# A change to a kernel

A Trainium2 kernel in Tile for eight cores. Each change is traced through the code before it is run; then its result is given, and at the end why.

## The inputs

From the reference program:

~~~python
D_MODEL = 1024
BATCH = 1
SEQ = 256
DEPTH = 2
GRID_W = 64
HEAD_DIM = 64
A_HEADS = 8
A_KV_HEADS = 2
A_GROUPS = A_HEADS // A_KV_HEADS
Q_BLOCK = 128
ROPE_THETA = 10000.0
POOL_WINDOWS = (2, 4, 8, 16)
POOL_GROUP = 128
POOL_WIDTH = POOL_GROUP * len(POOL_WINDOWS)
C_HEADS = 8
NA_ROWS = 8
NA_COLS = 16
A_Q = A_HEADS * HEAD_DIM
A_KV = A_KV_HEADS * HEAD_DIM
C_W = C_HEADS * HEAD_DIM
N_BRANCH = 3
BRANCH_WIDTH = 512
IN_WIDTHS = (A_Q, A_KV, A_KV, POOL_WIDTH, C_W, C_W, C_W, N_BRANCH * D_MODEL)
D_IN = sum(IN_WIDTHS)
D_FF = 2816
CONV_W = 3
EPS = 1e-6
kernel_name = "hybrid_gated_axial_pool_natten_encoder"
_drawn_inputs = setup_float32
def setup_float32(seed: int = 0) -> dict:
    key = jax.random.key(0)
    ks = jax.random.split(key, 20)
    n = lambda k, shape, s: jax.random.normal(k, shape, jnp.float32) * s
    L, D = DEPTH, D_MODEL
    return {
        "x": n(ks[0], (BATCH, SEQ, D), 1.0),
        "norm_mix_pre": 1.0 + n(ks[1], (L, D), 0.1),
        "norm_mix_post": 1.0 + n(ks[2], (L, D), 0.1),
        "norm_ffn_pre": 1.0 + n(ks[3], (L, D), 0.1),
        "norm_ffn_post": 1.0 + n(ks[4], (L, D), 0.1),
        "w_in": n(ks[5], (L, D, D_IN), D ** -0.5),
        "b_gate": n(ks[6], (L, N_BRANCH * D), 0.1),
        "qk_norm_q": 1.0 + n(ks[7], (L, HEAD_DIM), 0.1),
        "qk_norm_k": 1.0 + n(ks[8], (L, HEAD_DIM), 0.1),
        "w_pool": n(ks[9], (L, len(POOL_WINDOWS), POOL_GROUP, POOL_GROUP), POOL_GROUP ** -0.5),
        "pool_scale": 1.0 + n(ks[10], (L, POOL_WIDTH), 0.1),
        "rpb": n(ks[11], (L, C_HEADS, 2 * NA_ROWS - 1, 2 * NA_COLS - 1), 0.5),
        "w_branch": n(ks[12], (L, N_BRANCH, BRANCH_WIDTH, D), BRANCH_WIDTH ** -0.5),
        "w_out": n(ks[13], (L, D, D), D ** -0.5),
        "w_up": n(ks[14], (L, D, 2 * D_FF), D ** -0.5),
        "conv_w": n(ks[15], (L, CONV_W, 2 * D_FF), CONV_W ** -0.5),
        "conv_b": n(ks[16], (L, 2 * D_FF), 0.01),
        "w_down": n(ks[17], (L, D_FF, D), D_FF ** -0.5),
    }
def setup_float32(seed=0):
    import zlib
    import numpy as np
    out = dict(_drawn_inputs(seed))
    spreads = {}
    factors = {'qk_norm_q': 4.442, 'qk_norm_k': 4.386, 'conv_b': 4.959}
    for name, (base, spread) in spreads.items():
        noise = np.random.default_rng([zlib.crc32(name.encode()), seed]).standard_normal(out[name].shape)
        drawn = base * np.exp(spread * noise) if base else spread * noise
        out[name] = __import__('jax').numpy.asarray(drawn.astype(out[name].dtype))
    for name, factor in factors.items():
        out[name] = (out[name] * factor).astype(out[name].dtype)
    return out
def setup_inputs():
    return {k: jnp.asarray(v).astype(jnp.bfloat16) for k, v in setup_float32(0).items()}
~~~

## The kernel

This version passes the check below. Parts that the changes do not touch are left out, as marked.

~~~python
import numpy as np
import ml_dtypes
from concourse import mybir
import concourse.bass as bass
A = mybir.ActivationFunctionType
O = mybir.AluOpType
AX = mybir.AxisListType
BF = mybir.dt.bfloat16
F32 = mybir.dt.float32
ALL = ("core_a", "core_b", "hbm")
GROUPS = [list(range(8))]
EPS = 1e-6
# ... lines 13 to 24 left out
def _const_tables():
    cols = []
    pos = 0
    def add(name, arr):
# ... lines 29 to 33 left out
        cols.append(full)
    p = np.arange(128)
    add("ident", np.eye(128))
# ... lines 37 to 39 left out
    add("flip", flip)
    swp = np.zeros((128, 128))
    swp[p ^ 16, p] = 1
    add("swp", swp)
# ... lines 44 to 48 left out
    add("selp", sel)
    selr = np.zeros((128, 128))
    selr[rows % 16 < 4] = 1.0 / 1024
    add("selr", selr)
# ... lines 53 to 55 left out
    add("selc", selc)
# ... lines 57 to 60 left out
    add("m01", ok.astype(np.float32))
    add("mneg", np.where(ok, 0.0, NEG))
# ... lines 63 to 68 left out
    hi = np.arange(4).astype(np.float32)[None] * freq[:, None]
    lo = np.arange(64).astype(np.float32)[None] * freq[:, None]
    bh, bl = (b == 0)[:, None], (b == 1)[:, None]
    rope = np.concatenate(
        [
            np.where(bh, np.cos(hi), 0.0) * sc,
            np.where(bl, np.cos(lo), 0.0) * sc,
            np.where(bh, np.sin(hi), 0.0) * sg * sc,
            np.where(bl, np.sin(lo), 0.0) * sg * sc,
# ... lines 78 to 82 left out
    for r in range(8):
        w = (2, 4, 8, 16)[r // 2]
        tt = (r % 2) * 128 + np.arange(128)
        lo = np.clip(tt - w // 2, 0, 256)
        hi = np.clip(tt + w - w // 2, 0, 256)
        M = ((s[:, None] >= lo) & (s[:, None] < hi)) / (hi - lo)[None] - (s[:, None] == tt[None])
        mg[r] = M.reshape(2, 128, 128).transpose(1, 0, 2)
    return cb, rope, mg.astype(ml_dtypes.bfloat16)
def kernel(tc, ins, outs):
    nc = tc.nc
    out = outs[0]
    V, S, G, T = nc.vector, nc.scalar, nc.gpsimd, nc.tensor
# ... lines 95 to 101 left out
    with ExitStack() as es:
# ... lines 103 to 120 left out
        def ld(out, in_, depth=3):
# ... lines 122 to 127 left out
            big.append(d)
            return d
        ss_r = []
        for l in range(L):
            ss_r.append(sb.tile([128, 256], BF, name=f"ss_r{l}"))
# ... lines 133 to 138 left out
        fx_r = sb.tile([128, 8, 256], BF, name="fx_r")
        fs_r = sb.tile([128, 256], BF, name="fs_r")
        fo_r = [sb.tile([128, 8, 65], F32, name=f"fo_r{t}") for t in range(2)]
# ... lines 142 to 152 left out
        def ldq(out, in_):
            loadq.append(lambda: ld(out, in_))
# ... lines 155 to 159 left out
        def new_win(l):
            win.append(sb.tile([128, 8, 896], BF, name=f"win{l}", tag="win"))
# ... lines 162 to 193 left out
        def load_wup(l):
            wup.append([sb.tile([128, 8, 352], BF, name=f"wup{l}{h}", tag=f"wup{h}") for h in range(2)])
# ... lines 196 to 204 left out
        def load_wdn(l):
            wdp.append(sb.tile([128, 8, 256], BF, name=f"wdp{l}", tag="wdp"))
            wdt.append(sb.tile([96, 8, 128], BF, name=f"wdt{l}", tag="wdt"))
# ... lines 208 to 229 left out
        gfb = sb.tile([128, 128], BF, name="gfb")
# ... lines 231 to 240 left out
        G.dma_start(out=vra[0:16], in_=ins["norm_mix_pre"].rearrange("l (k c) -> (l k) c", k=8))
        for vi, nm in enumerate(("qk_norm_q", "qk_norm_k")):
            G.dma_start(out=vra[16:18, 64 * vi : 64 * vi + 64], in_=ins[nm][:, :])
        vrp = sb.tile([8, 128], BF, name="vrp")
        G.dma_start(out=vrb[0:16], in_=ins["norm_ffn_pre"].rearrange("l (k c) -> (l k) c", k=8))
        G.dma_start(out=vrb[16:18], in_=ins["norm_mix_post"][:, :])
        G.dma_start(out=vrb[18:20], in_=ins["norm_ffn_post"][:, :])
        G.dma_start(out=vrp[:], in_=ins["pool_scale"].rearrange("l (g c) -> (l g) c", g=4))
        def load_small():
            q = G
# ... lines 251 to 268 left out
        def pump(n, after=None):
            for i in range(n):
                f = loadq.pop(0)
                if i == 0 and after is not None:
                    gate[0] = after
                f()
        new_win(0)
        load_win(0, 0, 2)
        pump(2)
# ... lines 278 to 280 left out
        pump(2)
        load_braw(0, nc.sync)
        load_win(0, 4, 7)
        pump(4)
# ... lines 285 to 288 left out
        pump(len(loadq))
# ... lines 290 to 292 left out
        def fill(n):
            p = ps()
            for i in range(n):
                T.matmul(p[:], zz[:, 0:128], zz[:], start=True, stop=True)
        fill(5)
# ... lines 298 to 310 left out
        xb = sb.tile([128, 8, 256], BF, name="xb")
        x32 = sb.tile([128, 8, 256], F32, name="x32")
        xg = sb.tile([128, 8, 256], BF, name="xg")
        xf = sb.tile([128, 8, 256], BF, name="xf")
        rmg = sb.tile([128, 8, 256], BF, name="rmg", tag="rmg")
# ... lines 316 to 328 left out
        def T32(nm, **k):
            return tmp.tile([128, 256], F32, name=nm, **k)
        def gpre(l, k):
            return va[:, 8 * l + k : 8 * l + k + 1]
        def gffn(l, k):
            return vb[:, 8 * l + k : 8 * l + k + 1]
        def hold(i):
            return pp.tile([128, 512], F32, name=f"hold{i}", tag=f"hold{i}", bufs=1)
        def rope_tables(l, e):
# ... lines 338 to 340 left out
            for i in range(2):
                o = 68 * i
                e.tensor_tensor(
# ... lines 344 to 346 left out
                    O.add,
                )
        biasm = [sb.tile([128, 2, 256], BF, name=f"biasm{l}") for l in range(L)]
        def make_bias(l, e):
            for t in range(2):
# ... lines 352 to 355 left out
                e.tensor_tensor(
                    v3(biasm[l]), v3(biasm[l]), C("mneg").unsqueeze(1).broadcast_to([128, 4, 64]), O.add
# ... lines 358 to 363 left out
        def make_diag(l, e, a, b):
            if a == 0:
                dg.append(sb.tile([128, 18, 128], BF, name=f"dg{l}", tag="dg"))
# ... lines 367 to 372 left out
        def fuse_pool(l):
# ... lines 374 to 383 left out
            def finish():
# ... lines 385 to 387 left out
                S.copy(wfp[l][:].rearrange("p a b -> p (a b)"), pf[:])
            return finish
        def rstd_col():
            c = tmp.tile([128, 2], F32, name="rcol", bufs=2)
            S.activation(c[:], msc[:], A.Ln, bias=epsc[:])
            S.activation(c[:], c[:], A.Exp, scale=-0.5)
            return c
        def diag(out, c, e):
            for t in range(2):
                if e is S:
                    S.activation(out[:, t], ident, A.Copy, scale=c[:, t : t + 1])
# ... lines 399 to 408 left out
        def ecol(e):
            ec = tmp.tile([128, 2], F32, name="ec")
            V.tensor_scalar(ec[:], msc[:], EPS, EPS * EPS, O.mult, O.add)
            return diag(tmp.tile([128, 2, 128], BF, name="ed"), ec, e)
        sscr = tmp.tile([128, 1024], BF, name="sscr", tag="ot0")
        whl = sb.tile([128, 2, 8, 128], BF, name="whl", tag="rmg")
        for t in range(2):
            S.activation(sscr[:], xn[:, t], A.Square, accum_out=msc[:, t : t + 1])
        pts = [ps(BF), ps(BF)]
        def xtr(t, ks):
            for k in ks:
# ... lines 420 to 424 left out
        xtr(0, range(8))
        ptv = ps(BF)
        T.transpose(ptv[:, 0:32], vra[:, :], C("ident", 0, 32)[:, 0:32])
        xtr(1, range(8))
        fill(2)
        V.tensor_copy(va[:], ptv[:, 0:32])
        for h in range(4):
            V.tensor_copy(
                xb[:, 2 * h : 2 * h + 2].rearrange("p a b -> p (a b)"),
                pts[h // 2][:, 512 * (h % 2) : 512 * (h % 2) + 512],
            )
        def whi(k, e):
            if e is V:
                V.tensor_scalar(whl[:, 0, k], win[0][:, k, 0:128], gpre(0, k), None, O.mult)
            else:
                S.activation(whl[:, 0, k], win[0][:, k, 0:128], A.Copy, scale=gpre(0, k))
        for k in range(8):
            whi(k, S)
        for k in range(8):
            V.scalar_tensor_tensor(
                whl[:, 1, k], win[0][:, k, 0:128], gpre(0, k), whl[:, 0, k], O.mult, O.subtract
            )
        V.tensor_scalar(msc[:], msc[:], 1.0 / 1024, None, O.mult)
        ed0 = ecol(V)
        S.copy(swp32[:], C("swp"))
        for k in (0, 1, 2, 3):
            S.activation(xg[:, k], xb[:, k], A.Copy, scale=gpre(0, k))
        G.tensor_scalar(xg[:, 6], xb[:, 6], gpre(0, 6), None, O.mult)
        def rope0():
            gsp = ps()
            T.matmul(gsp[:, 0:2], swp32[:], va[:, 16:18], start=True, stop=True)
            return gsp
        def late_vectors():
            vps2 = ps(BF)
            T.transpose(vps2[:, 0:32], vrb[:, :], C("ident", 0, 32)[:, 0:32])
            T.transpose(vps2[:, 32:40], vrp[:, :], C("ident", 0, 8)[:, 0:8])
            for j in range(3):
                src = cv[:, j : 256 : 2] if j < 2 else cv[:, 256:352]
                n = 128 if j < 2 else 96
                T.transpose(vps2[0:n, 40 + 16 * j : 56 + 16 * j], src, C("ident", 0, 16)[:, 0:16])
            for t in range(2):
                T.transpose(vps2[:, 128 + 128 * t : 256 + 128 * t], xno[:, t], ident)
            return vps2
        def late_vectors1(vps2):
            S.copy(lvs[:, 0:72], vps2[:, 0:72])
            S.copy(lvs[0:96, 72:88], vps2[0:96, 72:88])
            S.copy(xown[:], vps2[:, 128:384])
        def late_vectors2(e):
            e.tensor_scalar(hb[:], vb[:, 20:26], 0.5, None, O.mult)
            e.tensor_scalar(hpm[:], vb[:, 16:18], 0.5, None, O.mult)
            e.tensor_tensor(gsq[:], vb[:, 16:20], vb[:, 16:20], O.mult)
            e.tensor_tensor(gfm[:], hpm[:], vb[:, 26:28], O.mult)
            e.tensor_tensor(gfg[:], vb[:, 18:19], vb[:, 28:29], O.mult)
            o = CB["selp"][0]
            for i, c in enumerate((0, 1, 2)):
                e.tensor_scalar(selw[:, i], cb[:, o + 16 : o + 32], gsq[:, c : c + 1], None, O.mult)
                e.tensor_tensor(selw[:, i], selw[:, i], cb[:, o : o + 16], O.add)
        selx = lambda: cb[:, CB["selp"][0] + 32 : CB["selp"][0] + 48]
        es.enter_context(nc.allow_low_precision("bf16")) if hasattr(nc, "allow_low_precision") else None
        allbufs = ys_r[:1] + yp_r[:1] + mg_r[:1] + ss_r + ac_r[0] + [mx_r, fg_r, fx_r, fs_r] + fo_r
        cc = es.enter_context(
            tc.collective(replica_groups=GROUPS, shared_outs=[b[:] for b in allbufs], sems=25)
        )
        sems = list(cc.sems)
        def bcast(dst, src, pattern="R p f -> S p R f"):
            sem = sems.pop(0)
            inc = cc.remote_dma_broadcast_einops(dst, src, remote_sem=sem, repeat=pattern)
# ... lines 492 to 498 stand in the diff
            sq = tmp.tile([128, 256], BF, name="sqmix")
            S.activation(sq[:], p[:, 0:256], A.Square, scale=scale_sq)
            p2 = ps()
            T.matmul(p2[0:16, 0:256], selx(), xm[:], start=True, stop=False)
            T.matmul(p2[0:16, 0:256], sel, sq[:], start=False, stop=True)
            pss = tmp.tile([16, 256], BF, name="pss")
            last = S.copy(pss[:], p2[0:16, 0:256])
            pay = tmp.tile([128, 256], BF, name="pay", bufs=2)
            V.tensor_scalar(pay[:], p[:, 0:256], gcol, None, O.mult)
            bcast(ssdst[:], pss[:], "R p f -> S (R p) f")
            bcast(xdst[:], pay[:])
            return pay, last
        def stats(ssr, e, mid=None):
            pr, prc = ps(), ps()
            for t in range(2):
                T.matmul(
                    prc[:, 3 * t : 3 + 3 * t], ssr[:, t * 128 : t * 128 + 128], C("selc"), start=True, stop=True
                )
            T.matmul(pr[:, 0:256], C("selr"), ssr[:], start=True, stop=True)
            pc = prc[:, 0:6].rearrange("p (t i) -> p t i", t=2)
            rc = tmp.tile([128, 2], F32, name="rc", bufs=2)
            S.activation(rc[:], pc[:, :, 0], A.Ln, bias=epsc[:])
            lr = T32("lr")
            S.activation(lr[:], pr[:, 0:256], A.Ln, bias=epsc[:])
            S.activation(rc[:], rc[:], A.Exp, scale=-0.5)
            a = tmp.tile([128, 2], F32, name="cha")
            V.tensor_tensor(a[:], pc[:, :, 1], rc[:], O.mult)
            V.tensor_tensor(a[:], a[:], pc[:, :, 2], O.add)
            e.tensor_tensor(a[:], a[:], rc[:], O.mult)
            e.tensor_tensor(msc[:], msc[:], a[:], O.add)
            r = T32("r")
            S.activation(r[:], lr[:], A.Exp, scale=-0.5)
            if mid is not None:
                mid()
            return r, rc, rstd_col()
        def xup(k, mix, r, old, new, e, t=None):
            if t is None:
                t = T32("xt0" if e is V else "xt1", bufs=2)
                e.tensor_tensor(t[:], mix[:, k], r[:], O.mult)
            e.tensor_tensor(new[:, k], old[:, k], t[:], O.add)
        def own_up(pay, r):
            t = T32("xt0", bufs=2)
            V.tensor_tensor(t[:], pay[:], r[:], O.mult)
            V.tensor_tensor(xown[:], xown[:], t[:], O.add)
        xa = {}
        RORD = list(range(8))
        for l in range(L):
            w = win[l]
            def wq(k, a, b):
                return w[:, k, a:b]
            t1s, sqa, u, sw, ff = T32("t1s"), tmp.tile([128, 256], BF, name="sqa"), T32("u"), T32("sw"), T32("ff")
            vu = tmp.tile([128, 2, 256], BF, name="vu")
            qc = tmp.tile([64, 256], BF, name="qc")
            kc = tmp.tile([64, 256], BF, name="kc")
            qa = tmp.tile([64, 256], F32, name="qa")
            ka = tmp.tile([64, 256], F32, name="ka")
            gps = [None] * 3
            vps = hold(2 if l == 0 else 0)
            def vmm(src, vp_, t):
                for k in range(8):
                    T.matmul(
                        vp_[:, t * 256 : t * 256 + 256],
                        src[:, k, t * 128 : t * 128 + 128],
                        wq(k, 256, 512),
                        start=(k == 0),
                        stop=(k == 7),
                    )
            def vev(t):
                if l == 0:
                    S.activation(vu[:, t], vps[:, t * 256 : t * 256 + 256], A.Copy, scale=rxc[:, t : t + 1])
                else:
                    S.activation(vbs[:, t], vps[:, t * 256 : t * 256 + 256], A.Copy, scale=rcx[:, t : t + 1])
                    S.activation(vu[:, t], vap[:, t * 256 : t * 256 + 256], A.Copy, scale=rxc[:, t : t + 1])
            def vadd(t):
                G.tensor_tensor(vu[:, t], vu[:, t], vbs[:, t], O.add)
            def gmm(n, ks):
                if gps[n] is None:
                    gps[n] = hold(n)
                for k in ks:
                    T.matmul(
                        gps[n][:, 0:256],
                        wq(k, 512 + 128 * n, 640 + 128 * n),
                        xg[:, k],
                        start=(k == 0),
                        stop=(k == 7),
                    )
            def gsl(ks):
                for k in ks:
                    gmm(0, [k])
                    gmm(1, [k])
            t2p = hold(1)
            if l == 0:
                t1 = ps()
                for i in range(2):
                    for k in range(8):
                        T.matmul(
                            t1[:, 0:256], whl[:, i, k], xb[:, k], start=(i == 0 and k == 0), stop=(i == 1 and k == 7)
                        )
                    if i == 0:
                        gsp = rope0()
                ed = ed0
                V.tensor_copy(gsw[:], gsp[:, 0:2])
                rope_tables(0, V)
                S.copy(t1s[:], t1[:, 0:256])
                S.activation(sqa[:], t1[:, 0:256], A.Square)
                rxc = rstd_col()
                d32 = col_diag(rxc, G)
                make_bias(0, G)
            else:
                tb = ps()
                r, rc, rxc = stats(fs_r, G)
                for k in range(8):
                    T.matmul(tb[:, 0:256], wq(k, 0, 128), fg_r[:, k], start=(k == 0), stop=(k == 7))
                vmm(fg_r, vps, 0)
                vbs = tmp.tile([128, 2, 256], BF, name="vbs")
                rcx = tmp.tile([128, 2], F32, name="rcx")
                V.tensor_tensor(t1s[:], tb[:, 0:256], r[:], O.mult)
                V.tensor_tensor(t1s[:], t1s[:], xa["t1"][:], O.add)
                S.activation(sqa[:], t1s[:], A.Square)
                for k in range(7):
                    G.tensor_tensor(rmg[:, k], fg_r[:, k], r[:], O.mult)
                ed = ecol(V)
                V.tensor_tensor(rcx[:], rc[:], rxc[:], O.mult)
                d32 = col_diag(rxc, S)
            swp, fps = ps(), ps()
            T.matmul(swp[:, 0:256], swp32[:], t1s[:], start=True, stop=True)
            T.matmul(fps[:, 0:256], blk64[:], sqa[:], start=True, stop=False)
            for t in range(2):
                T.matmul(fps[:, t * 128 : t * 128 + 128], one[:], ed[:, t], start=False, stop=(t == 1))
            S.activation(ff[:], fps[:, 0:256], A.Ln)
            S.activation(ff[:], ff[:], A.Exp, scale=-0.5)
            V.tensor_tensor(u[:], t1s[:], ropet[l][:, 0:256], O.mult)
            if l == 0:
                for k in (4, 5):
                    V.tensor_scalar(xg[:, k], xb[:, k], gpre(0, k), None, O.mult)
                lv = late_vectors()
            V.tensor_tensor(sw[:], swp[:, 0:256], ropet[l][:, 256:512], O.mult)
            V.tensor_tensor(u[:], u[:], sw[:], O.add)
            if l == 0:
                V.tensor_scalar(xg[:, 7], xb[:, 7], gpre(0, 7), None, O.mult)
            rxp = rowb(d32)
            rx = T32("rx")
            S.copy(rx[:], rxp[:, 0:256])
            for k in range(8):
                T.matmul(
                    t2p[:, 0:256], wq(k, 128, 256), (xg if l == 0 else fg_r)[:, k], start=(k == 0), stop=(k == 7)
                )
            V.tensor_tensor(qa[:], u[0:64], ff[0:64], O.mult)
            V.tensor_tensor(ka[:], u[64:128], ff[64:128], O.mult)
            if l == 1:
# ... lines 649 to 656 stand in the diff
                for k in range(2):
                    G.tensor_scalar(xf[:, k], xb[:, k], gffn(0, k), None, O.mult)
            nms = [tmp.tile([128, 2], F32, name=f"nm{br}") for br in range(2)]
            Ps = [tmp.tile([128, 2, 256], BF, name=f"P{br}") for br in range(2)]
            sms = [tmp.tile([128, 2], F32, name=f"sm{br}") for br in range(2)]
            rss = [tmp.tile([128, 2], F32, name=f"rs{br}") for br in range(2)]
            Ds = [tmp.tile([128, 2, 128], BF, name=f"D{br}") for br in range(2)]
            PTs = [tmp.tile([128, 2, 256], BF, name=f"PT{br}") for br in range(2)]
            sps, pts2 = [None, None], [None, None]
            def smax(br, t):
                V.tensor_reduce(nms[br][:, t : t + 1], sps[br][t][:, 0:256], AX.X, O.max, negate=True)
            def expo(br, t):
                S.activation(
                    Ps[br][:, t],
                    sps[br][t][:, 0:256],
                    A.Exp,
                    bias=nms[br][:, t : t + 1],
                    accum_out=sms[br][:, t : t + 1],
                )
            def dmat(br, t):
                V.reciprocal(rss[br][:, t : t + 1], sms[br][:, t : t + 1])
                V.tensor_scalar(Ds[br][:, t], ident, rss[br][:, t : t + 1], None, O.mult)
            def ptmm(br, t):
                if t == 0:
                    pts2[br] = [ps(), ps()]
                for kt in range(2):
                    T.matmul(
                        pts2[br][t][:, kt * 128 : kt * 128 + 128],
                        Ps[br][:, t, kt * 128 : kt * 128 + 128],
                        Ds[br][:, t],
                        start=True,
                        stop=True,
                    )
            def ptcp(br, t):
                o = PTs[br][:, :, t * 128 : t * 128 + 128]
                i = pts2[br][t][:, 0:256].rearrange("p (a b) -> p a b", a=2)
                if t:
                    S.copy(o, i)
                else:
                    V.tensor_copy(o, i)
            def pvmm(br, yp):
                lo = 64 - 64 * br
                for kt in range(2):
                    T.matmul(
                        yp[lo : lo + 64, 256:512], vu[:, kt, lo : lo + 64], PTs[br][:, kt], start=(kt == 0), stop=(kt == 1)
                    )
            K8, KA, KB = range(8), range(4), range(4, 8)
            ypay = tmp.tile([128, 256], BF, name="ypay")
            dpay = tmp.tile([128, 128], BF, name="dpay")
            th = tmp.tile([128, 3, 256], BF, name="th")
            sps[1] = [ps(), ps()]
            for t in range(2):
                T.matmul(sps[1][t][:, 0:256], qa[:, t * 128 : t * 128 + 128], ka[:], start=True, stop=True)
            if l == 1:
                vmm(fg_r, vps, 1)
                t2s = T32("t2s")
                V.tensor_tensor(t2s[:], t2p[:, 0:256], r[:], O.mult)
                V.tensor_tensor(t2s[:], t2s[:], xa["t2"][:], O.add)
            else:
                t2s = t2p
                vmm(xg, vps, 0)
            smax(1, 0)
            expo(1, 0)
            smax(1, 1)
            expo(1, 1)
            V.scalar_tensor_tensor(qc[:], t2s[0:64, 0:256], 0.125, rx[0:64, 0:256], O.mult, O.mult)
            V.tensor_tensor(kc[:], t2s[64:128, 0:256], rx[64:128, 0:256], O.mult)
            sps[0] = [ps(), ps()]
            for t in range(2):
                o = sps[0][t][:, 0:256]
                T.matmul(o, C("flip"), biasm[l][:, t], start=True, stop=False)
                T.matmul(o, qc[:, t * 128 : t * 128 + 128], kc[:], start=False, stop=True)
# ... lines 729 to 736 stand in the diff
                vmm(xg, vps, 1)
            else:
                fill(1)
            smax(0, 0)
            expo(0, 0)
            dmat(1, 1)
            ptmm(1, 1)
            smax(0, 1)
            expo(0, 1)
            if l == 0:
# ... lines 747 to 798 stand in the diff
                for k in range(4, 8):
                    V.tensor_scalar(xf[:, k], xb[:, k], gffn(0, k), None, O.mult)
            za, zb, zc = ps(), ps(), ps()
            for g in range(4):
                T.matmul(
                    zb[:, 0:256].rearrange("p (a t) -> p a t", a=2),
                    wfp[l][:, g],
                    yp_r[l][:, 2 * g : 2 * g + 2],
                    start=(g == 0),
                    stop=(g == 3),
                )
            for rr in range(8):
# ... lines 811 to 829 stand in the diff
                    wk = (
                        wup[l][h][:, k, j:256:2] if j < 2 else wup[l][h][:, k, 256:352]
                    )
                    T.matmul(
                        bank[0:n, (1 - h) * 256 : (1 - h) * 256 + 256],
                        wk,
                        src[:, k],
                        start=((split or h == 1) and k == KORD[0]),
                        stop=((split or h == 0) and k == KORD[-1]),
                    )
            def upa(j, h, ks=KORD):
                if len(ups) == j:
                    ups.append(hold(j))
                upmm(ups[j], j, h, xf, False, ks)
            def uev(j):
                n = 128 if j < 2 else 96
                ua = tmp.tile([128, 2, 256], BF, name=f"ua{j}")
# ... lines 847 to 858 stand in the diff
                upa(1, 1)
# ... lines 860 to 874 stand in the diff
                load_win(1, 0, 7)
                load_win(1, 7, 10)
                load_branch(1)
                load_wo(1)
                pump(11, e3)
                load_braw(1, nc.sync)
                nc.sync.dma_start(out=gfb[:], in_=ins["norm_ffn_post"][1:2, :].broadcast_to([128, 128]))
# ... lines 882 to 892 stand in the diff
                upmm(ubk[j, h], j, h, fg_r, True)
            ubs, cps = {}, {}
            tts = {}
            def ubev(j, h):
                n = 128 if j < 2 else 96
                s = 1 - h
                tt = tmp.tile([128, 256], BF, name="tt", bufs=4)
                V.tensor_tensor(tt[0:n], ubk[j, h][0:n, s * 256 : s * 256 + 256], r[0:n], O.mult)
                V.tensor_tensor(tt[0:n], tt[0:n], uas[j][0:n, s], O.add)
                tts[j, h] = tt
            def ubfin(j, h):
                n = 128 if j < 2 else 96
                s = 1 - h
                V.tensor_tensor(ubt[j % 2][0:n, s, 1:257], tts[j, h][0:n], rfb[0:n], O.mult)
                ubs[j] = ubt[j % 2]
            def conv(j, h):
                n = 128 if j < 2 else 96
                cp = ps()
                for wi in range(3):
                    T.matmul(
                        cp[0:n, 0:256],
                        dg[l][0:n, (h * 3 + j) * 3 + wi, 0:n],
                        ubs[j][0:n, 1 - h, wi : wi + 256],
                        start=(wi == 0),
                        stop=(wi == 2),
                    )
                cps[j, h] = cp
            def gact(j):
                n = 128 if j < 2 else 96
                ge = tmp.tile([128, 256], BF, name="ge", bufs=2)
                S.activation(ge[0:n], cps[j, 1][0:n, 0:256], A.Gelu_apprx_tanh, bias=ccol(l, 1, j, 3))
                act = tmp.tile([128, 256], BF, name="act", bufs=2)
                ai = V.scalar_tensor_tensor(act[0:n], cps[j, 0][0:n, 0:256], ccol(l, 0, j, 3), ge[0:n], O.add, O.mult)
                bcast(ac_r[l][j][:], act[0:n])
                return ai
            def xs(ks, e):
                for k in ks:
                    xup(k, mx_r, r, old, new, e)
            def xgc(ks):
                if l == 0:
                    for k in ks:
                        S.activation(xg[:, k], x32[:, k], A.Copy, scale=gpre(1, k))
            upb(0, 1)
# ... lines 936 to 941 stand in the diff
            S.copy(rfb[:], rfp[:, 0:256])
            S.preload_act_table_set(GEL)
            ubev(0, 0)
            xs((7, 6, 5, 4), G)
            ubfin(0, 1)
            ubfin(0, 0)
            ubev(1, 1)
            upb(1, 0)
            conv(0, 1)
            conv(0, 0)
            ubfin(1, 1)
# ... lines 953 to 959 stand in the diff
            conv(1, 0)
            xs((3, 2), G)
            xgc((7, 6))
            upb(2, 1)
            ubev(2, 1)
            ubfin(2, 1)
            upb(2, 0)
# ... lines 967 to 978 stand in the diff
            if l == 0:
                own_up(pay, r)
                w1 = win[1]
                fp = ps()
                def dmm(j):
                    for rr in range(8):
                        T.matmul(
                            fp[:, 0:256],
                            wdn(j, rr),
                            ac_r[l][j][:, rr],
                            start=(j == 0 and rr == 0),
                            stop=(j == 2 and rr == 7),
# ... lines 991 to 1008 stand in the diff
                    for k in range(8):
                        T.matmul(
                            vap[:, t * 256 : t * 256 + 256],
                            xg[:, k, t * 128 : t * 128 + 128],
                            w1[:, k, 256:512],
                            start=(k == 0),
                            stop=(k == 7),
                        )
                make_bias(1, V)
            else:
# ... lines 1019 to 1025 stand in the diff
                                fp[t][:, 0:128],
                                ac_r[l][j][:, rr, t * 128 : t * 128 + 128],
                                wdn(j, rr),
# ... lines 1029 to 1040 stand in the diff
                    for k in range(8):
                        T.transpose(pt[:, k * 128 : k * 128 + 128], xb[:, k, t * 128 : t * 128 + 128], ident)
                    if t:
# ... lines 1044 to 1060 stand in the diff
~~~

## The check

Each version is built for the chip and then run in the instruction-level simulator with its race detector on. The run must end, and the outputs must be finite and agree with the reference within bounds. A version can fail by a data race, a semaphore race, a deadlock, NaN or inf, wrong values, a read of memory that it has not written, or a refusal by the build. The simulator fills memory that was never written with NaN and refuses most reads of bytes that still belong to an earlier tile. Tile gives a tile its slot at its first write; tiles of one tag take their slots in the order in which the code first writes them, while other ready work may be reordered; a deadlock over slots is found when the kernel is built.

## Change 1, to the kernel above

~~~diff
--- before.py
+++ after.py
@@ -492,7 +492,7 @@
             cc.wait_inc(sem, inc, acquire=[dst])
         def send_post(p, scale_sq, gcol, g2, sel, ssdst, xdst):
             payg = tmp.tile([128, 256], BF, name="payg")
-            V.tensor_scalar(payg[:], p[:, 0:256], g2, None, O.mult)
+            S.activation(payg[:], p[:, 0:256], A.Copy, scale=g2)
             bcast(fg_r[:], payg[:])
             xm = tmp.tile([128, 256], BF, name="xm")
             V.scalar_tensor_tensor(xm[:], p[:, 0:256], gcol, xown[:], O.mult, O.mult)
@@ -649,8 +649,10 @@
                 vev(0)
                 vadd(0)
                 G.tensor_tensor(rmg[:, 7], fg_r[:, 7], r[:], O.mult)
-                for k in range(4):
-                    G.tensor_tensor(xg[:, k], xg[:, k], rmg[:, k], O.add)
+                def xgadd(ks):
+                    for k in ks:
+                        G.tensor_tensor(xg[:, k], xg[:, k], rmg[:, k], O.add)
+                xgadd((0, 1))
             else:
                 late_vectors1(lv)
                 late_vectors2(G)
@@ -729,8 +731,7 @@
             vev(0 if l == 0 else 1)
             if l == 1:
                 vadd(1)
-                for k in range(4, 8):
-                    G.tensor_tensor(xg[:, k], xg[:, k], rmg[:, k], O.add)
+                xgadd((2, 3))
             dmat(1, 0)
             ptmm(1, 0)
             if l == 0:
@@ -747,52 +748,56 @@
                 vev(1)
             ptcp(1, 0)
             ptcp(1, 1)
+            dmat(0, 0)
+            ptmm(0, 0)
+            dmat(0, 1)
+            ptmm(0, 1)
+            ptcp(0, 0)
             ypd = ps()
             for t in range(2):
                 T.matmul(ypd[:, 0:128], vu[:, t, 128:256], mgt[:, t], start=(t == 0), stop=(t == 1))
-            dmat(0, 0)
-            ptmm(0, 0)
             V.tensor_copy(dpay[:], ypd[:, 0:128])
             bcast(yp_r[l][:], dpay[:])
-            dmat(0, 1)
-            ptmm(0, 1)
             pvmm(1, ypd)
-            fill(1)
-            ptcp(0, 0)
+            gmm(0, KA)
             ptcp(0, 1)
             S.copy(ypay[0:64], ypd[0:64, 256:512])
             bcast(ys_r[l][0:64], ypay[0:64])
             pvmm(0, ypd)
             e1 = V.tensor_copy(ypay[64:128], ypd[64:128, 256:512])
             bcast(ys_r[l][64:128], ypay[64:128])
-            pump(4, e1)
+            pump(4 if l == 0 else 6, e1)
             S.preload_act_table_set(GEL)
             def gfin(n):
                 gt = T32("gt", bufs=2)
                 V.tensor_tensor(gt[:], gps[n][:, 0:256], rx[:], O.mult)
                 S.activation(th[:, n], gt[:], A.Tanh, bias=hb[:, 3 * l + n : 3 * l + n + 1], scale=0.5)
+            if l == 1:
+                for q in (2, 3):
+                    V.tensor_tensor(
+                        xg[:, 2 * q : 2 * q + 2], xg[:, 2 * q : 2 * q + 2], rmg[:, 2 * q : 2 * q + 2], O.add
+                    )
             fuse2 = fuse_pool(l)
             if l == 0:
-                for k in range(4, 8):
-                    V.tensor_scalar(xf[:, k], xb[:, k], gffn(0, k), None, O.mult)
                 for k in (2, 3):
                     G.tensor_scalar(xf[:, k], xb[:, k], gffn(0, k), None, O.mult)
                 rope_tables(1, G)
             else:
                 for k in (7, 6, 5, 4, 3):
                     xup(k, fx_r, r, x32, x32, G)
-                xup(0, fx_r, r, x32, x32, V)
-            gmm(1, K8)
+            gmm(1, KA)
+            gmm(0, KB)
+            gfin(0)
+            gmm(1, KB)
+            fuse2()
             gfin(1)
-            gmm(0, K8)
-            fuse2()
-            gfin(0)
             gmm(2, K8)
             if l == 1:
-                xup(1, fx_r, r, x32, x32, V)
+                xup(0, fx_r, r, x32, x32, V)
             gfin(2)
             if l == 1:
-                for k in (7, 6, 0, 5):
+                xup(1, fx_r, r, x32, x32, V)
+                for k in (7, 6, 5, 0, 4, 1, 3):
                     S.activation(xf[:, k], x32[:, k], A.Copy, scale=gffn(1, k))
             S.preload_act_table_set(NLE)
             if l == 0:
@@ -811,19 +816,21 @@
                 T.matmul(za[:, 0:256], wbac[l][0:64, rr], ys_r[l][0:64, rr], start=(rr == 0), stop=(rr == 7))
             for rr in range(8):
                 T.matmul(zc[:, 0:256], wbac[l][64:128, rr], ys_r[l][64:128, rr], start=(rr == 0), stop=(rr == 7))
-            ms = []
-            for n, z in ((1, zb), (0, za), (2, zc)):
-                m = T32(f"m{n}")
-                V.scalar_tensor_tensor(m[:], th[:, n], 1.0, z[:, 0:256], O.add, O.mult)
-                ms.append(m)
-                if n == 0:
-                    V.tensor_tensor(ms[0][:], ms[0][:], ms[1][:], O.add)
+            ms = [T32(f"m{n}") for n in range(3)]
+            zs = (za, zb, zc)
+            def mz(n):
+                V.scalar_tensor_tensor(ms[n][:], th[:, n], 1.0, zs[n][:, 0:256], O.add, O.mult)
+            mz(1)
+            mz(0)
+            mz(2)
+            V.tensor_tensor(ms[0][:], ms[0][:], ms[1][:], O.add)
             mpay = tmp.tile([128, 256], BF, name="mpay")
             e2 = V.tensor_tensor(mpay[:], ms[0][:], ms[2][:], O.add)
             bcast(mg_r[l][:], mpay[:])
-            pump(2, e2)
+            if l == 0:
+                pump(2, e2)
             ups, uas, ubk = [], [], {}
-            KORD = (7, 6, 0, 5, 1, 4, 3, 2)
+            KORD = (7, 6, 5, 0, 4, 1, 3, 2)
             def upmm(bank, j, h, src, split=False, ks=KORD):
                 n = 128 if j < 2 else 96
                 for k in ks:
@@ -847,12 +854,14 @@
                 S.copy(ua[0:n].rearrange("p a b -> p (a b)"), ups[j][0:n])
                 uas.append(ua)
             if l == 0:
+                for k in range(4, 8):
+                    V.tensor_scalar(xf[:, k], xb[:, k], gffn(0, k), None, O.mult)
                 make_diag(0, V, 0, 9)
                 make_diag(0, G, 9, 18)
             else:
                 xup(2, fx_r, r, x32, x32, V)
                 own_up(pay, r)
-                for k in (1, 4, 3, 2):
+                for k in (2,):
                     S.activation(xf[:, k], x32[:, k], A.Copy, scale=gffn(1, k))
             if l == 0:
                 upa(0, 1)
@@ -860,15 +869,17 @@
                 upa(2, 1)
             else:
                 for j in range(3):
-                    upa(j, 1, KORD[:4])
+                    upa(j, 1, KORD[:5])
+                for j in range(2):
+                    upa(j, 1, KORD[5:])
             mp = ps()
             for rr in range(8):
                 T.matmul(mp[:, 0:256], wo[l][:, rr], mg_r[l][:, rr], start=(rr == 0), stop=(rr == 7))
             if l == 0:
                 fill(3)
             else:
-                for j in range(2):
-                    upa(j, 1, KORD[4:])
+                upa(2, 1, KORD[5:])
+                upa(0, 0, KORD[:5])
             pay, e3 = send_post(mp, 0.5, hpm[:, l : l + 1], gfm[:, l : l + 1], selw[:, l], ss_r[l], mx_r)
             if l == 0:
                 new_win(1)
@@ -882,11 +893,11 @@
             else:
                 pump(3, e3)
                 make_diag(1, V, 0, 18)
-                upa(2, 1, KORD[4:])
-            upa(0, 0)
+            upa(0, 0, KORD if l == 0 else KORD[5:])
             uev(0)
-            upa(1, 0)
-            r, rc, rfc = stats(ss_r[l], V, lambda: uev(1))
+            if l == 1:
+                upa(1, 0)
+            r, rc, rfc = stats(ss_r[l], V, (lambda: uev(1)) if l == 1 else None)
             old, new = (xb, x32) if l == 0 else (x32, xb)
             def upb(j, h):
                 ubk[j, h] = ps() if h else hold(j)
@@ -936,6 +947,9 @@
             upb(0, 0)
             d32 = col_diag(rfc, V)
             ubev(0, 1)
+            if l == 0:
+                upa(1, 0)
+                uev(1)
             upb(1, 1)
             rfp = rowb(d32)
             rfb = tmp.tile([128, 256], BF, name="rfb")
@@ -953,7 +967,7 @@
             ubev(1, 0)
             ubfin(1, 0)
             gact(0)
-            xs((0,), V)
+            xs((0, 1), V)
             upa(2, 0)
             uev(2)
             conv(1, 1)
@@ -967,12 +981,11 @@
             ubev(2, 0)
             ubfin(2, 0)
             gact(1)
-            xgc((5, 0))
+            xgc((5, 0, 4, 1, 3))
             conv(2, 1)
             conv(2, 0)
-            xs((1,), V)
             e4 = gact(2)
-            xgc((4, 3, 2, 1))
+            xgc((2,))
             S.preload_act_table_set(NLE)
             def wdn(j, rr):
                 return wdp[l][:, rr, 128 * j : 128 * j + 128] if j < 2 else wdt[l][:, rr]
@@ -991,18 +1004,21 @@
                         )
                 def apart(nm, c):
                     p = ps()
-                    for k in (7, 6, 5, 0, 4, 3, 2, 1):
-                        T.matmul(p[:, 0:256], w1[:, k, c : c + 128], xg[:, k], start=(k == 7), stop=(k == 1))
+                    for k in KORD:
+                        T.matmul(
+                            p[:, 0:256], w1[:, k, c : c + 128], xg[:, k], start=(k == KORD[0]), stop=(k == KORD[-1])
+                        )
                     xa[nm] = T32("xa" + nm)
-                    S.copy(xa[nm][:], p[:, 0:256])
+                    return lambda: S.copy(xa[nm][:], p[:, 0:256])
                 dmm(0)
-                apart("t1", 0)
+                apart("t1", 0)()
                 dmm(1)
                 dmm(2)
                 load_wup(1)
                 load_wdn(1)
-                apart("t2", 128)
+                t2cp = apart("t2", 128)
                 pay, e5 = send_post(fp, 1.0, vb[:, 18:19], gfg[:], selw[:, 2], fs_r, fx_r)
+                t2cp()
                 pump(10, e5)
                 vap = hold(2)
                 for t in range(2):
@@ -1019,7 +1035,7 @@
                 fp = [ps(), ps()]
                 payo = [tmp.tile([128, 65], F32, name=f"payo{t}") for t in range(2)]
                 scr = tmp.tile([128, 128], F32, name="scr")
-                for j in range(3):
+                def dmt(j):
                     for t in range(2):
                         for rr in range(8):
                             T.matmul(
@@ -1029,12 +1045,7 @@
                                 start=(j == 0 and rr == 0),
                                 stop=(j == 2 and rr == 7),
                             )
-                    if j < 2:
-                        fill(2)
-                for t in range(2):
-                    V.tensor_tensor(payo[t][:, 0:64].bitcast(BF), fp[t][:, 0:128], gfb[:], O.mult)
-                    S.activation(scr[:], fp[t][:, 0:128], A.Square, accum_out=payo[t][:, 64:65])
-                    bcast(fo_r[t][:], payo[t][:])
+                dmt(0)
                 x1n = sb.tile([128, 2, 1024], BF, name="x1n", tag="xn")
                 for t in range(2):
                     pt = ps(BF)
@@ -1044,17 +1055,42 @@
                         S.copy(x1n[:, t], pt[:])
                     else:
                         V.tensor_copy(x1n[:, t], pt[:])
+                dmt(1)
+                dmt(2)
+                for t in range(2):
+                    S.activation(scr[:], fp[t][:, 0:128], A.Square, accum_out=payo[t][:, 64:65])
+                    V.tensor_tensor(payo[t][:, 0:64].bitcast(BF), fp[t][:, 0:128], gfb[:], O.mult)
+                    bcast(fo_r[t][:], payo[t][:])
                 ots = [tmp.tile([128, 8, 128], BF, name=f"ot{t}", tag=f"ot{t}") for t in range(2)]
-                for t in range(2):
+                fo = [fo_r[t][:].bitcast(BF) for t in range(2)]
+                x1v = [x1n[:, t].rearrange("p (r c) -> p r c", r=8) for t in range(2)]
+                rns = []
+                def osum(t):
                     ssn = tmp.tile([128, 1], F32, name="ssn", bufs=2)
                     V.tensor_reduce(ssn[:], fo_r[t][:, :, 64], AX.X, O.add)
                     rn = tmp.tile([128, 1], F32, name="rnn", bufs=2)
                     S.activation(rn[:], ssn[:], A.Ln, bias=epsc[:], scale=1.0 / 1024)
                     S.activation(rn[:], rn[:], A.Exp, scale=-0.5)
-                    fo = fo_r[t][:].bitcast(BF)
-                    x1v = x1n[:, t].rearrange("p (r c) -> p r c", r=8)
-                    lo, hi = slice(0, 4), slice(4, 8)
-                    S.activation(ots[t][:, hi], fo[:, hi, 0:128], A.Copy, scale=rn[:])
-                    V.scalar_tensor_tensor(ots[t][:, lo], fo[:, lo, 0:128], rn[:], x1v[:, lo], O.mult, O.add)
-                    V.tensor_tensor(ots[t][:, hi], ots[t][:, hi], x1v[:, hi], O.add)
-                    nc.sync.dma_start(out=out[0, 128 * t : 128 * t + 128], in_=ots[t][:])
+                    rns.append(rn)
+                def oact(t, sl):
+                    S.activation(ots[t][:, sl], fo[t][:, sl, 0:128], A.Copy, scale=rns[t][:])
+                def ofma(t, sl):
+                    V.scalar_tensor_tensor(
+                        ots[t][:, sl], fo[t][:, sl, 0:128], rns[t][:], x1v[t][:, sl], O.mult, O.add
+                    )
+                def oadd(t, sl):
+                    V.tensor_tensor(ots[t][:, sl], ots[t][:, sl], x1v[t][:, sl], O.add)
+                def ost(t, sl, a, b):
+                    nc.sync.dma_start(out=out[0, 128 * t : 128 * t + 128, 128 * a : 128 * b], in_=ots[t][:, sl])
+                lo, hi = slice(0, 4), slice(4, 8)
+                osum(0)
+                ofma(0, lo)
+                osum(1)
+                oact(0, hi)
+                oadd(0, hi)
+                ost(0, slice(0, 8), 0, 8)
+                ofma(1, lo)
+                ost(1, lo, 0, 4)
+                oact(1, hi)
+                oadd(1, hi)
+                ost(1, hi, 4, 8)
~~~

### Trace

1. Hunks in order.
- `send_post`: `payg` moves from V to S.
- l=1: the G adds into `xg` become `xgadd((0,1))`, then `xgadd((2,3))`. Chunks 4..7 go to V, later, in pairs.
- Attention tail: `ptmm(0,·)` now precedes `ypd`. `gmm(0, KA)` replaces a fill, and the gate matmuls split into KA/KB.
- l=1 pumps become 6, 0, 3 (were 4, 2, 3).
- `xup`, `xf` and `KORD` are reordered, and `ms` is restructured.
- `upa` is regrouped. At l=0 `upa(1,0)` and `uev(1)` move after `ubev(0,1)`.
- `xs((0,1))` and `xgc` are regrouped. `apart` returns its copy.
- The last projection becomes `dmt`, with x1n's transposes after `dmt(0)`. The output stage is regrouped, and tile 1 is stored in two halves.

2. `S.activation(payg[:], p[:, 0:256], A.Copy, scale=g2)`: PSUM to SBUF with a per-partition scale. The Trainium skill (ScalarE page) allows PSUM operands and a `[128,1]` pointer scale. `vev` uses the same form. `g2` is `gfm[:, l:l+1]` or `gfg[:]`, written in `late_vectors2`, which is traced at l=0 before either send. Their tile dtypes are in left-out lines. `p` is then read by V and S; Tile orders those reads. Legal as printed.

3. Does `gmm(0, KA)` read unfinished `xg` at l=1? It reads chunks 0..3, written by `xgadd((0, 1))` and `xgadd((2, 3))`, both earlier in code. `gmm(1, KA)` does the same. KB needs 4..7: q=2 gives `xg[:, 4:6]` and q=3 gives `xg[:, 6:8]`, both before `gmm(0, KB)`. `rmg` 0..6 come from the stats branch and 7 from `rmg[:, 7]`. All eight chunks are covered once, and `xgadd` is defined and called only at l=1. At l=0 chunks 0–3 and 6 are written at the start, 4, 5 and 7 before `t2p`.

4. Is `hold(0)` free that early? At l=1 `vps = hold(0)`; its last reader is `vev(1)`, placed before `dmat(1, 0)`, so ahead of `gmm(0, KA)`. At l=0 `vps` is `hold(2)`, with `vev(1)` before `ptcp(1, 0)`. `hold(1)` held `t2p`, read by `kc` (l=0) or `t2s` (l=1) earlier. Each gate has a single start at k=0 and stop at k=7, and gates 0 and 1 sit in different banks, so neither start clears the other's bits.

5. Can the `ps()` order deadlock? First writes now run sps1×2, sps0×2, pts1×2, pts0×2, ypd. The pool depth is in left-out lines; three hold banks leave at most five of eight. With five, if pts1×2 and pts0×2 still hold four, ypd needs sps0[1] released. `expo(0, 1)` does that and depends on nothing in ypd. pts1's readers `ptcp(1,0)` and `ptcp(1,1)` also precede pts0's writes. No cycle. In ypd the `dpay` group in columns 0:128 is complete before `pvmm` starts columns 256:512; a start clears bits, not data, so `dpay` reads intact values.

6. `gfin(0)` runs after `gmm(0, KB)`, `gfin(1)` after `gmm(1, KB)`, `gfin(2)` after `gmm(2)`. `fuse2()` still precedes `zb`, the reader of `wfp`. `mz` writes ms[1], ms[0], ms[2] under three separate tags, and the sum has the same terms. Nothing is dropped.

7. Does every `xf` chunk exist before `upa`? At l=0: 0,1 (G), 2,3 (G), 4..7 (V), the last now just before `make_diag` and ahead of `upa(0, 1)`. At l=1 S writes 7,6,5,0,4,1,3, and x32 for those comes from the G loop 7..3 and V `xup(0)`, `xup(1)`. Chunk 2 follows `xup(2)`. KORD[:5] is 7,6,5,0,4; KORD[5:] is 1,3,2. Complete.

8. The shared bank in `upmm`: start only at h=1, k=7; stop only at h=0, k=2. For j=0 at l=1 the order is (0,1) first five, (0,1) last three, (0,0) first five, (0,0) last three. The start cleared the whole bank for these quadrants, so columns 256:512 overwrite on first touch and then add. j=2 gets its last three of h=1 before `upa(2, 0)`. Correct sums.

9. Does `upa(0, 0, KORD[:5])` at l=1 read `wup[1][0]` before its load is queued? It used to follow `pump(3, e3)`; now only six l=1 loads precede it, plus those in `pump(10, e5)`. The load list is left out. By e5, `load_wup(1)` precedes `load_wdn(1)` in the queue. If the l=1 pumps drain it, the last three entries are at the tail. `load_wdn` fills two tiles, so at least two of those three are w_down's. A chunk of `wup[1][0]` could be third only if w_down takes exactly two loads. The printed lines do not settle this; it stays the one open read. The early pumps themselves write slots whose l=0 readers are all earlier in code.

10. l=0: `uev(1)` now follows `ubev(0, 1)`. `uas` must be appended in order 0, 1, 2: `uev(0)`, `uev(1)`, `uev(2)`, yes. `ubev(1, 1)` needs uas[1], and it follows. `upb(1, 0)` takes `hold(1)` after `uev(1)` has read it. `stats` accepts `mid=None`.

11. `xs((0, 1), V)` precedes `xgc((5, 0, 4, 1, 3))`; chunks 3 and 2 come from `xs((3, 2), G)` and 7..4 from the first G call. `xgc` covers 7,6,5,0,4,1,3,2 before `apart`. `apart` starts at KORD[0]=7 and stops at KORD[-1]=2. `t2cp()` holds one bank beside fp and p2; three live tiles fit, and `xa["t2"]` is copied before l=1 reads it.

12. Can a peer overwrite a receive buffer early? Round three of `fg_r` follows all cores' mg. A core's mg depends on th, hence every `rmg` chunk, and on `ypay`, hence both `vmm` and both score paths. Every `fg_r` read thus precedes the send. `mx_r` chunk 1 at l=0 feeds x32, xg and then l=1's gates, which precede that buffer's next round. The broadcasts still number 13 + 12 = 25, equal to `sems=25`.

13. Final stage: `dmt(0)` starts fp at rr=0 and `dmt(2)` stops at rr=7. The transposes between use other banks, and two fp plus two pt fit. They read `xb`, complete through `xs`. `payo` has both parts written before its bcast. `rns` has index 0 before `ofma(0, lo)` and index 1 before `ofma(1, lo)`. Tile 0's lo and hi are written before `ost(0, slice(0, 8), 0, 8)`. Tile 1 stores 0:512 and 512:1024, four 128-column chunks each, so the element counts match. Tile orders each store after its writers.

14. Weighing: no printed line yields a fault. The riskiest new access is `upa(0, 0, KORD[:5])` on `wup[1][0]`; queue order, with w_up ahead of w_down and only three loads left, makes it likely closed. `gmm(0, KA)` on `hold(0)` is closed by `vev(0 if l == 0 else 1)`. A pass is forecast; the fallback is an unwritten weight read.

Verdict before the run: it passes the check (chance of passing: 82 in 100).

### Result

The version passed the check.

## Why change 1 passed

A near version read memory that it had not written, or went out of bounds:

~~~text
concourse.bass_interp.WorkerFailure: Worker process crashed during simulation: 1 (exit code 1), 2 (exit code 1), 4 (exit code 1), 5 (exit code 1), 6 (exit code 1), 7 (exit code 1), 8 (exit code 1)
Worker 1 raised RuntimeError: Attempt to read data for sbuf tensor vu_1024 (id: 171) accessed memory that's potentially conflicting with
- vu_308 (line 550, id: 84)
(The other workers' errors are in this exception's `raised`, and on stderr.)
~~~

From that version to this one:

~~~diff
--- before.py
+++ after.py
@@ -654,6 +654,4 @@
                         G.tensor_tensor(xg[:, k], xg[:, k], rmg[:, k], O.add)
                 xgadd((0, 1))
-                vadd(1)
-                xgadd((2, 3))
             else:
                 late_vectors1(lv)
@@ -732,4 +730,7 @@
                 T.matmul(o, qc[:, t * 128 : t * 128 + 128], kc[:], start=False, stop=True)
             vev(0 if l == 0 else 1)
+            if l == 1:
+                vadd(1)
+                xgadd((2, 3))
             dmat(1, 0)
             ptmm(1, 0)
~~~

The easiest place to break is the second half of the local V path at l=1. `vev(1)` writes both operands of that half on S: `vbs[:, t]` from `vps`, then `vu[:, t]` from `vap`. `vadd(1)` reads both on G and rewrites `vu[:, 1]`. `vu` is a new tile each layer under one tag, so at l=1 its slot may hold the earlier layer's data.

The line that keeps it right is `vev(0 if l == 0 else 1)`, which stands before `vadd(1)` in the passing version. The change rewrites the adds beside it and leaves `vadd(1)` where it was.

The near version called `vadd(1)` right after `xgadd((0, 1))`, before `vmm(fg_r, vps, 1)` and `vev(1)`. At that point only `vev(0)` had run, so half 1 of the new `vu` had no writer. The message reports the consequence: a read of `vu_1024` met bytes that still belong to `vu_308`, likely the l=0 tile.

The deciding rule comes from the code and the message: Tile orders a read after writes already traced, so a write that stands later in the code cannot serve it. `xgadd((2, 3))`, moved with it, was no fault: its `xg` and `rmg` chunks were already written there.

On a chip. No chip run of this version is shown, and a pass in the simulator leaves that open.

The trace in hindsight. The forecast was right. Steps 3, 4, 8 and 10 carried it: full coverage of `xg`, `hold(0)` released by `vev(1)`, the KORD starts and stops, and the order of `uas`. The recounts hold: 13 + 12 broadcasts make 25, and the l=1 pumps 6, 0, 3 total 9 as before.

Step 5's list of first writes holds for l=0 only. At l=1 the `else` branch calls `fill(1)`, which first-writes one more `ps()` tile between the two tiles of `pts2[1]`, so the slot that the step gives `ypd` does not follow there. That tile has no reader, so it adds no cycle and the step's conclusion stands. The trace never set `vadd(1)` against `vev(1)`, the pair that the near version broke; step 4 cites `vev(1)` only for the bank.

Step 5 rested on a pool depth in left-out lines, and step 9 left the load list open. The pass settles both for this build: no slot deadlock, and no unwritten read of `wup`.

To carry over. When in-place adds on one engine are moved earlier to fill a gap, check for each half of the tile that the call writing that half, here `vev(t)`, already stands above the add in the code.
